# A change to a kernel

A Trainium2 kernel in raw Bass. Each change is traced through the code before it is run; then its result is given, and at the end why.

## The inputs

From the reference program:

~~~python
D_MODEL = 1024
BATCH = 1
SEQ = 1024
DEPTH = 2
N_META = 16
N_MIXERS = 2
N_CONV_LAYERS = (DEPTH + 1) // 2
N_GLA_LAYERS = DEPTH // 2
DN_ALPHA = (2 * DEPTH) ** 0.25
DN_BETA = (8 * DEPTH) ** -0.25
LN_EPS = 1e-5
RMS_EPS = 1e-6
CONV_CH = D_MODEL
CONV_TAPS = 31
CONV_IN = 3 * CONV_CH
GLA_HEADS = 4
GLA_DK = D_MODEL // 2
GLA_DV = D_MODEL
GLA_HK = GLA_DK // GLA_HEADS
GLA_HV = GLA_DV // GLA_HEADS
GLA_GATE_RANK = 16
GLA_TAU = 16.0
GLA_CHUNK = 64
GLA_IN = 2 * GLA_DK + 2 * GLA_DV + GLA_GATE_RANK
DEPTH_2 = 1
D_PLE = 256
D_MIX = D_MODEL
ATTN_HEADS = 8
HEAD_DIM = 64
D_ATTN = ATTN_HEADS * HEAD_DIM
POOL_WINDOWS = (2, 4, 8, 16)
POOL_GROUPS = len(POOL_WINDOWS)
D_POOL = D_MIX - D_ATTN
POOL_CH = D_POOL // POOL_GROUPS
D_IN = 3 * D_ATTN + ATTN_HEADS + D_POOL
D_FF = int(math.ceil(8 * D_MODEL / 3 / 256) * 256)
Q_BLOCK = 128
_drawn_inputs = setup_inputs
def setup_inputs(seed=0):
    out = dict(first_inputs(seed))
    for name, value in second_inputs(seed + 1).items():
        if name != "x":
            out[name + "_2"] = value
    return out
def setup_inputs(seed=0):
    import zlib
    import numpy as np
    out = dict(_drawn_inputs(seed))
    spreads = {}
    factors = {'conv_b_in': 8.0,
     'conv_b_dw': 8.0,
     'conv_norm_g': 8.0,
     'conv_norm_b': 8.0,
     'gla_b_a': 8.0,
     'gla_norm_g': 25.161,
     'g_ple_2': 3.591,
     'conv_b_out': 2.79}
    for name, (base, spread) in spreads.items():
        noise = np.random.default_rng([zlib.crc32(name.encode()), seed]).standard_normal(out[name].shape)
        drawn = base * np.exp(spread * noise) if base else spread * noise
        out[name] = __import__('jax').numpy.asarray(drawn.astype(out[name].dtype))
    for name, factor in factors.items():
        out[name] = (out[name] * factor).astype(out[name].dtype)
    return out
~~~

## The kernel

This version passes the check below. Parts that the changes do not touch are left out, as marked.

~~~python
from contextlib import ExitStack
import concourse.bass as bass
from concourse import mybir
ALU = mybir.AluOpType
ACT = mybir.ActivationFunctionType
F32 = mybir.dt.float32
F32R = mybir.dt.float32r
I32 = mybir.dt.int32
P = 128
D = 1024
SEQ = 1024
META = 16
T = META + SEQ
KT = D // P
NX = SEQ // P
HALF = 512
TAPS = 31
SIDE_TAPS = 7
PAD = TAPS - 1
ALPHA = 4 ** 0.25
LN_EPS = 1e-5
RMS_EPS = 1e-6
UNIT = 256
GH, GK, GV = 4, 128, 256
TAU = 16.0
# ... lines 26 to 46 stand in the diff
    def step(self, eng, ins):
        self.n += 1
        ins.then_inc(self.sem, 1)
        eng.wait_ge(self.sem, self.n)
def after(eng, sem, value, base=0):
    if value > 0:
        eng.wait_ge(sem, base + value)
def hybrid_block(nc, I, out):
    ctx = ExitStack()
    with ctx:
        base = (nc.sbuf_base + 31) // 32 * 32
        def at(name, shape, off, dt=F32):
            return nc.alloc_sbuf_tensor_at(name, shape, dt, offset=base + off)
        def sem(name):
            return ctx.enter_context(nc.semaphore(name))
        C0 = 0
        A0 = 3200
        A1 = A0 + KT * T * 4
        S0 = A0 + 2 * KT * T * 4
        SLOT = 2 * KT * UNIT * 4
        W0 = S0 + 3 * SLOT
        O0 = W0 + 16384
        Z0 = O0 + KT * T * 4
# ... lines 70 to 80 left out
        raw = at("raw", [P, KT, UNIT], W0)
        raw_z = at("raw_z", [P, KT, UNIT], Z0 + KT * (T + PAD) * 4)
        SLOTS = [S0, S0 + SLOT, S0 + 2 * SLOT, Z0, Z0 + SLOT, W0]
        wh = [at(f"wh{s}", [P, KT, UNIT], o, F32R) for s, o in enumerate(SLOTS)]
        wl = [at(f"wl{s}", [P, KT, UNIT], o + SLOT // 2, F32R) for s, o in enumerate(SLOTS)]
        wh_rows, wl_rows = [[w[:].rearrange("p k n -> p (k n)").rearrange("p (f n) -> p f n", f=2) for w in part] for part in (wh, wl)]
# ... lines 87 to 145 left out
        mix_t = at("mix_t", [P, KT, SEQ], A0)
        mo_raw = at("mo_raw", [P, KT, D], S0)
        mo_h = at("mo_h", [P, KT, D], Z0, F32R)
        mo_l_pool, mo_l_v6 = at("mo_l_pool", [P, 4, D], S0 + 2 * SLOT, F32R), at("mo_l_v6", [P, NX, 4, P], W0, F32R)
        B0 = A0 + KT * SEQ * 4
        scaled7 = [at(f"scaled7_{s}", [P, D], B0 + s * 4096) for s in range(2)]
        normed7 = [at(f"normed7_{s}", [P, D], B0 + 8192 + s * 4096) for s in range(2)]
        rows7 = [at(f"rows7_{s}", [P, D], B0 + 16384 + s * 4096) for s in range(2)]
        raw_f = at("raw_f", [P, KT, UNIT], B0 + 24576)
# ... lines 155 to 174 stand in the diff
        sq9e = at("sq9e", [P, D], O0 + 16384)
        PS = ctx.enter_context(nc.psum_tensor("PS", [P, 8, 512], F32))
        def banks(b, n, cols=None):
            return PS[:, b:b + n, :].rearrange("p b n -> p (b n)")[:, 0:cols or n * 512]
        def blocks(b):
            return PS[:, b:b + 2, :].rearrange("p b (q n) -> p (b q) n", n=P)
        h1_rows = nc.dram_tensor("h1_rows", (SEQ, D), F32, kind="Internal").ap()
        h2_rows = nc.dram_tensor("h2_rows", (SEQ, D), F32, kind="Internal").ap()
        h3_rows = nc.dram_tensor("h3_rows", (SEQ, D), F32, kind="Internal").ap()
# ... lines 184 to 190 left out
        def unit_src(w, col):
            return w[:, col:col + UNIT].rearrange("(k p) n -> p k n", p=P)
        raw_ready, unit_hi, unit_ready = sem("raw_ready"), sem("unit_hi"), sem("unit_ready")
        turned, part_hi, part_lo = sem("turned"), sem("part_hi"), sem("part_lo")
        H1, N5, N7 = 9, 18, 26
        dense_done, dense_left = sem("dense_done"), sem("dense_left")
        row_var, row_std = sem("row_var"), sem("row_std")
# ... lines 198 to 204 stand in the diff
        ROWS5, ROWS7, ROWS9 = 48, 112, 176
        H1_OUT, H2_OUT, H3_OUT, OUT = [32, 48, 48], [32, 48], [96, 112], [160, 176]
        dve_own, act_own, pool_own = Chain(sem("dve_own")), Chain(sem("act_own")), Chain(sem("pool_own"))
        raw_z_ready, raw_f_ready = sem("raw_z_ready"), sem("raw_f_ready")
        def raw_of(u):
# ... lines 210 to 214 left out
        def load_rows(sp, u, w, q):
            buf, ready, _ = raw_of(u)
            sp.dma_start(buf[:].rearrange("p k n -> p (k n)").rearrange("p (f n) -> p f n", f=2),
                         w[q * UNIT:(q + 1) * UNIT, :].rearrange("(f p) n -> p f n", p=P)).then_inc(ready, 16)
        def load_unit(sp, u):
            buf, ready, units = raw_of(u)
            if u != units[0]:
                sp.wait_ge(unit_ready, units[units.index(u) - 1] + 1)
            if u < 8:
                for s in range(2):
                    sp.dma_start(raw[:, :, s * P:(s + 1) * P], I["conv_w_in"][0][:, u * P + s * D:u * P + s * D + P]
                                       .rearrange("(k p) n -> p k n", p=P)).then_inc(raw_ready, 16)
                return
            if u < U_CO:
                src = unit_src(I["conv_w_in"][0], 2 * D + (u - 8) * UNIT)
# ... lines 230 to 232 left out
            elif u in U_GO:
                load_rows(sp, u, I["gla_w_out"][0], U_GO.index(u))
                return
            elif u < U_AQK:
                src = unit_src(I["gla_w_in"][0], (u - U_GQK if u < U_GR else U_GR - U_GQK + U_R.index(u)) * UNIT)
            elif u < U_AU:
                src = unit_src(I["w_in_2"][0], (u - U_AQK) * UNIT)
            elif u < U_AV:
                src = unit_src(I["w_in_2"][0], 3 * HALF + AH + (u - U_AU) * UNIT)
# ... lines 242 to 254 stand in the diff
            return 16 * (units.index(u) + 1 + (min(u + 1, 8) if u not in U_Z + U_F else 0))
        def unit_high(act, u, slot):
            buf, ready, _ = raw_of(u)
            act.wait_ge(ready, raw_count(u))
            nc.scalar.copy(wh[slot][:], buf[:]).then_inc(unit_hi, 1)
        def unit_low(pool, u, slot):
            pool.wait_ge(unit_hi, u + 1)
            nc.gpsimd.tensor_tensor(wl[slot][:], raw_of(u)[0][:], wh[slot][:].bitcast(F32), ALU.subtract).then_inc(unit_ready, 1)
        def split_unit(pool, u, slot):
            buf, ready, _ = raw_of(u)
            pool.wait_ge(ready, raw_count(u))
            nc.gpsimd.tensor_copy(wh[slot][:], buf[:]).then_inc(unit_hi, 1)
            unit_low(pool, u, slot)
        def split_unit_fast(dve, u, slot):
            buf, ready, _ = raw_of(u)
            dve.wait_ge(ready, raw_count(u))
            nc.vector.tensor_copy(wh[slot][:], buf[:]).then_inc(unit_hi, 1)
            dve.wait_ge(unit_hi, u + 1)
            nc.vector.tensor_tensor(wl[slot][:], buf[:], wh[slot][:].bitcast(F32), ALU.subtract).then_inc(unit_ready, 1)
        def products(terms, chunks, out_of):
            for n, (sh, sl, mh, ml) in enumerate(terms):
                for m, (s, x) in enumerate(((sh, mh), (sh, ml), (sl, mh))):
                    for c, (c0, cn) in enumerate(chunks):
                        last = nc.tensor.matmul(out_of(c, cn), s, x[:, c0:c0 + cn], start=n == 0 and m == 0,
                                                stop=n == len(terms) - 1 and m == 2)
            return last
        def channel_part(h, l, t, chunks, c, bank, x=(xh, xl)):
            c0, cn = chunks[c]
            cols = slice(t * P, (t + 1) * P)
            return products([(h[:, k, cols], l[:, k, cols], x[0][:, k, c0:c0 + cn], x[1][:, k, c0:c0 + cn]) for k in range(KT)],
                            [(0, cn)], lambda _, n: PS[:, bank + c, 0:n])
        def channel_tile(h, l, t, chunks, bank, x=(xh, xl)):
            return products([(h[:, k, t * P:(t + 1) * P], l[:, k, t * P:(t + 1) * P], x[0][:, k, :], x[1][:, k, :])
                             for k in range(KT)], chunks, lambda c, cn: PS[:, bank + c, 0:cn])
# ... lines 289 to 291 left out
        def dense_split(act_of, w_of, bank):
            return products([act_of(k) + w_of(k) for k in range(KT)], [(0, HALF), (HALF, HALF)], lambda c, cn: PS[:, bank + c, :])
        def dense_stage(act_of, w_of, bank, first=False, last=False):
            for k in range(KT):
                for half in range(2):
                    ins = nc.tensor.matmul(PS[:, bank + half, :], act_of(k), w_of(k)[:, half * HALF:(half + 1) * HALF],
                                           start=first and k == 0, stop=last and k == KT - 1)
            return ins
# ... lines 300 to 313 left out
        def inputs_sync(sp):
            rows = [(0, TAPS, I["conv_w_dw"][0]), (TAPS, 1, I["conv_b_dw"]), (TAPS + 1, 1, I["conv_norm_g"]),
# ... lines 316 to 318 left out
            for t, (c0, n) in enumerate(TILES):
                after(sp, turned, t - 3)
                src = meta_rows if t == 0 else row_tile(x_rows, t - 1)
# ... lines 322 to 370 left out
        def out_of_banks(eng_op, dst, bank, width=352, cols=T):
# ... lines 372 to 374 left out
        VEC_TAPS = TAPS - SIDE_TAPS
# ... lines 376 to 508 left out
            def low(c):
                c0, cn = CHUNKS4[c]
                dve.wait_ge(gated_hi, c + 1)
                cols = slice(c0, c0 + cn)
                nc.vector.tensor_tensor(xl[:, :, cols], fine(c), xh[:, :, cols].bitcast(F32), ALU.subtract).then_inc(gated_lo, 1)
# ... lines 514 to 549 left out
            def high(c):
                c0, cn = CHUNKS4[c]
                act.wait_ge(conv_gated, c + 1)
                nc.scalar.copy(xh[:, :, c0:c0 + cn], fine(c)).then_inc(gated_hi, 1)
# ... lines 554 to 572 left out
        QK_SLOTS = (4, 1, 0, 1)
# ... lines 574 to 652 left out
            def low(t):
                c0, n = TILES[t]
                dve.wait_ge(part_hi, H1 + t + 1)
                nc.vector.tensor_tensor(xl[:, :, c0:c0 + n], blocks(6)[:, :, 0:n],
                                        xh[:, :, c0:c0 + n].bitcast(F32), ALU.subtract).then_inc(part_lo, 1)
# ... lines 658 to 673 left out
            def high(t):
                c0, n = TILES[t]
                act.wait_ge(turned, H1 + t + 1)
                nc.scalar.copy(xh[:, :, c0:c0 + n], blocks(6)[:, :, 0:n]).then_inc(part_hi, 1)
# ... lines 678 to 832 left out
        R_STEPS = 3 * KT
# ... lines 834 to 975 left out
        def gla_vector(dve):
# ... lines 977 to 993 left out
            def exponents(c, g):
# ... lines 995 to 997 left out
                for l in GROUPS[g]:
# ... lines 999 to 1002 left out
                    last = nc.vector.tensor_tensor(e[:, :, 1, :], x[:, :, 1, :], ref, ALU.subtract)
# ... lines 1004 to 1017 left out
            for c in range(len(TILES)):
# ... lines 1019 to 1040 left out
                if c < NX:
# ... lines 1042 to 1045 left out
                    else:
                        dve.wait_ge(o_done, c)
                        for h in range(GH):
                            last = nc.vector.scalar_tensor_tensor(out=state[:, h, :], in0=state[:, h, :],
# ... lines 1050 to 1057 left out
        def gla_pool(pool):
            for c, (c0, n) in enumerate(TILES):
# ... lines 1060 to 1065 left out
                for g, group in enumerate(GROUPS):
                    pool.wait_ge(arg_exp, 2 * (c - 1) + g + 1)
                    for l in group:
                        e, ql, kl = head_blocks(level_arg(l), l), head_blocks(q, l), head_blocks(k, l)
                        nc.gpsimd.tensor_tensor(e[:, :, :, 0, :], e[:, :, :, 0, :], kl[:, :, :, 0, :], ALU.mult)
                        last = nc.gpsimd.tensor_tensor(e[:, :, :, 1, :], e[:, :, :, 1, :], ql[:, :, :, 1, :], ALU.mult)
# ... lines 1072 to 1203 left out
            def high(j):
                act.wait_ge(turned, N5 + j + 1)
                nc.scalar.copy(xh[:, :, j * P:(j + 1) * P], blocks(6)).then_inc(part_hi, 1)
# ... lines 1207 to 1225 left out
            def low(j):
                cols = slice(j * P, (j + 1) * P)
                dve.wait_ge(part_hi, N5 + j + 1)
                nc.vector.tensor_tensor(xl[:, :, cols], blocks(6), xh[:, :, cols].bitcast(F32), ALU.subtract).then_inc(part_lo, 1)
# ... lines 1230 to 1366 left out
        w_high, w_low, x_high, x_low = (sem(s) for s in ("w_high", "w_low", "x_high", "x_low"))
# ... lines 1368 to 1377 left out
        def step(s):
            turn, h = divmod(s, AH)
            return NX - 1 - turn, turn, h
# ... lines 1381 to 1675 left out
        (ff_tile, y7_std, h3_done, h3_std, n7_done) = (
            sem(s) for s in ("ff_tile", "y7_std", "h3_done", "h3_std", "n7_done"))
# ... lines 1678 to 1707 left out
        def mix_out_tensor(pe):
# ... lines 1709 to 1712 left out
            def mix_products(q, e, halves=(0, 1)):
                for k in range(4 * e, 4 * e + 4):
                    for m in range(3):
                        for half in halves:
                            ins = mix_product(q, e, k, m, half)
# ... lines 1718 to 1742 left out
            part = lambda t, c: channel_part(wh[0], wl[0], t, CHUNKS2, c, 2 * t, (xh7, xl7))
# ... lines 1744 to 1755 left out
        def mix_out_scalar(act):
            def high(j):
                act.wait_ge(turned, N7 + j + 1)
                nc.scalar.copy(xh7[:, :, block_cols(row_of(j))], blocks(6)).then_inc(part_hi, 1)
# ... lines 1760 to 1786 left out
        def mix_out_vector(dve):
# ... lines 1788 to 1792 left out
            def low(j):
                cols = block_cols(row_of(j))
                dve.wait_ge(part_hi, N7 + j + 1)
                nc.vector.tensor_tensor(xl7[:, :, cols], blocks(6), xh7[:, :, cols].bitcast(F32), ALU.subtract)\
                    .then_inc(part_lo, 1)
            for j in range(NX):
# ... lines 1799 to 1802 left out
                nc.vector.scalar_tensor_tensor(out=y[:], in0=banks(half_bank(j, 1), 2), scalar=mix_ss[:, j, 1:2], in1=y[:],
                                               op0=ALU.mult, op1=ALU.add).then_inc(dense_left, 1)
# ... lines 1805 to 1810 left out
                nc.vector.tensor_tensor(x[:], x[:], y[:], ALU.add).then_inc(h3_done, 1)
# ... lines 1812 to 1814 left out
                dve_own.step(dve, nc.vector.reciprocal(stat[:, 18:19], stat[:, 17:18]))
                nc.vector.scalar_tensor_tensor(out=normed7[j % 2][:], in0=rows7[j % 2][:], scalar=stat[:, 18:19],
                                               in1=gain7[1][:], op0=ALU.mult, op1=ALU.mult).then_inc(n7_done, 1)
                if j == 1:
                    inverses(NX - 1, NX)
            low(NX - 2)
            low(NX - 1)
# ... lines 1822 to 1953 stand in the diff
                sp.dma_start(rows9[s][:], row_tile(h3_rows, s)).then_inc(rows_in[s], 16)
            for j in range(NX):
                s = j % 2
                if j + 2 < NX:
                    sp.wait_ge(h4_done, j + 1)
                    sp.dma_start(rows9[s][:], row_tile(h3_rows, j + 2)).then_inc(rows_in[s], 16)
                sp.wait_ge(out_ready, j + 1)
                sp.dma_start(row_tile(out[0], j), out_row[s][:]).then_inc(rows_out[s], 16)
            for s in range(2):
# ... lines 1963 to 1970 stand in the diff
                                               ident[:])
            last.then_inc(p_turned, 1)
        def final_tensor(pe):
            def embed(j):
                after(pe, e_n, j)
                for k in range(2):
                    for half in range(2):
                        last = nc.tensor.matmul(PS[:, 6 + half, :], p_t[:, k, j * P:(j + 1) * P],
                                                w_ple_proj[:, k, half * HALF:(half + 1) * HALF], start=k == 0, stop=k == 1)
                last.then_inc(e_done, 1)
            def turn(j):
                pe.wait_ge(h4_done, j + 1)
                after(pe, act9_lo, j)
# ... lines 1984 to 1999 stand in the diff
                    turn(j + 1)
# ... lines 2001 to 2017 stand in the diff
            def high(j):
                act.wait_ge(h4_turned, j + 1)
                after(act, dense_done, j - 1, Y9)
                nc.scalar.copy(act9h[j % 2][:], blocks(4)).then_inc(act9_hi, 1)
            def embed_norm(j):
                act.wait_ge(e_done, j + 1)
                act_own.step(act, nc.scalar.activation(sq9e[:], banks(6, 2), ACT.Square, accum_out=stat[:, 3:4]))
# ... lines 2025 to 2030 left out
            for j in range(NX):
# ... lines 2032 to 2035 left out
                act.wait_ge(dense_done, Y9 + j + 1)
# ... lines 2037 to 2040 left out
        def final_vector(dve):
# ... lines 2042 to 2057 left out
            def low(j):
                dve.wait_ge(act9_hi, j + 1)
                nc.vector.tensor_tensor(act9l[j % 2][:], blocks(4), act9h[j % 2][:].bitcast(F32), ALU.subtract).then_inc(act9_lo, 1)
# ... lines 2061 to 2079 left out
        def _(sp):
# ... lines 2081 to 2091 left out
        def _(pe):
# ... lines 2093 to 2106 left out
        def _(act):
# ... lines 2108 to 2169 left out
~~~

## The check

Each version is built for the chip and then run in the instruction-level simulator with its race detector on. The run must end, and the outputs must be finite and agree with the reference within bounds. A version can fail by a data race, a semaphore race, a deadlock, NaN or inf, wrong values, a read of memory that it has not written, or a refusal by the build. The simulator fills memory that was never written with NaN and refuses most reads of bytes that still belong to an earlier tile.

## Change 1, to the kernel above

~~~diff
--- before.py
+++ after.py
@@ -26,21 +26,17 @@
 RANK = 16
 LEVELS = 7
 AH, AD = 8, 64
-FGROUPS = 11
+FPAIRS = 22
 MASKED = 1e30
 BIG = 3e38
 TILES = [(0, META)] + [(META + P * j, P) for j in range(NX)]
 CHUNKS3 = [(0, 352), (352, 352), (704, 336)]
 CHUNKS4 = [(0, 176), (176, 176), (352, 352), (704, 336)]
 CHUNKS2 = [(0, 512), (512, 512)]
-U_CONV, U_CO, U_GQK, U_GV, U_GR, U_AQK, U_AU, U_AV, U_FFN, U_END = 0, 12, 16, 20, 24, 32, 36, 38, 40, 73
+U_CONV, U_CO, U_GQK, U_GV, U_GR, U_AQK, U_AU, U_AV, U_FFN, U_END = 0, 12, 16, 20, 24, 32, 36, 38, 40, 42
 U_R, U_GO = (U_GR, U_GR + 1, U_GR + 2, U_GR + 4), (U_GR + 3, U_GR + 5, U_GR + 6, U_GR + 7)
 U_Z = (U_CO + 1, U_CO + 3, U_GQK, U_GQK + 1, U_GO[0], U_GO[1], U_GO[3])
 U_F = (U_FFN, U_FFN + 1)
-def u_gate(g):
-    return U_FFN if g == 0 else U_FFN + 2 + 3 * (g - 1)
-def u_down(g):
-    return U_FFN + 4 + 3 * g if g < FGROUPS - 1 else U_END - 1
 class Chain:
     def __init__(self, sem):
         self.sem, self.n = sem, 0
@@ -155,20 +151,26 @@
         gain7 = [at(f"gain7_{s}", [P, D], Z0 + 32768 + s * 4096) for s in range(2)]
         xh7 = at("xh7", [P, KT, SEQ], O0, F32R)
         xl7 = at("xl7", [P, KT, SEQ], A0, F32R)
-        ffh = [at(f"ffh{b}", [P, 2, SEQ], B0 + b * 16384, F32R) for b in range(2)]
-        ffl = [at(f"ffl{b}", [P, 2, SEQ], B0 + b * 16384 + 8192, F32R) for b in range(2)]
         ff_acc = at("ff_acc", [P, NX, D], Z0)
-        ff_silu = at("ff_silu", [P, 2, SEQ], Z0 + 32768)
-        ff_prod = [at(f"ff_prod{t}", [P, SEQ], W0 + 8192 + t * 4096) for t in range(2)]
-        ple_raw = at("ple_raw", [P, KT, D], O0)
-        ple_h, ple_l = at("ple_h", [P, KT, D], S0 + SLOT, F32R), at("ple_l", [P, KT, D], A0, F32R)
-        p_stage = at("p_stage", [P, NX, 2 * P], Z0 + 32768)
-        p_t = at("p_t", [P, 2, SEQ], W0 + 8192)
+        scratch = at("scratch", [P, 4, HALF], Z0 + 32768)
+        ffh, ffl = at("ffh", [P, SEQ], W0 + 8192, F32R), at("ffl", [P, SEQ], W0 + 12288, F32R)
+        dn_raw = at("dn_raw", [P, D], S0)
+        dnh, dnl = at("dnh", [P, D], S0 + 4096, F32R), at("dnl", [P, D], S0 + 8192, F32R)
+        ring4 = [at(f"ring4_{n}", [P, 4, P], S0 + 12288 + 2048 * n, F32R) for n in range(2)]
+        SUM_AT = {1: S0 + 2 * SLOT, 2: B0 + 16384, 3: B0, 4: S0 + SLOT}
+        sum_h = {n: at(f"sum{n}_h", [P, 4, HALF], o, F32R) for n, o in SUM_AT.items()}
+        sum_l = {n: at(f"sum{n}_l", [P, 4, HALF], o + 8192, F32R) for n, o in SUM_AT.items()}
+        sum_f = {n: at(f"sum{n}_f", [P, 4, HALF], o + 8192) for n, o in SUM_AT.items()}
+        ple_raw = [at("ple_raw0", [P, 4, D], B0 + 16384), at("ple_raw1", [P, 4, D], S0 + 2 * SLOT)]
+        ple_h = [at("ple_h0", [P, 4, D], B0, F32R), at("ple_h1", [P, 4, D], S0 + SLOT, F32R)]
+        ple_l = [at("ple_l0", [P, 4, D], B0 + 16384, F32R), at("ple_l1", [P, 4, D], S0 + 2 * SLOT, F32R)]
+        p_stage = at("p_stage", [P, KT, D], O0)
+        p_t = at("p_t", [P, 2, SEQ], Z0 + 32768)
         w_ple_proj = at("w_ple_proj", [P, 2, D], W0)
-        gain9 = [at(f"gain9_{s}", [P, D], B0 + 16384 + s * 4096) for s in range(2)]
-        rows9 = [at(f"rows9_{s}", [P, D], B0 + 24576 + s * 4096) for s in range(2)]
-        act9h = [at(f"act9h_{s}", [P, KT, P], S0 + s * 8192, F32R) for s in range(2)]
-        act9l = [at(f"act9l_{s}", [P, KT, P], S0 + 4096 + s * 8192, F32R) for s in range(2)]
+        gain9 = [at(f"gain9_{s}", [P, D], A0 + s * 4096) for s in range(2)]
+        rows9 = [at(f"rows9_{s}", [P, D], A0 + 8192 + s * 4096) for s in range(2)]
+        act9h = [at(f"act9h_{s}", [P, KT, P], A0 + 16384 + s * 8192, F32R) for s in range(2)]
+        act9l = [at(f"act9l_{s}", [P, KT, P], A0 + 20480 + s * 8192, F32R) for s in range(2)]
         out_row = [at(f"out_row{s}", [P, D], O0 + s * 4096) for s in range(2)]
         e_row = at("e_row", [P, D], O0 + 8192)
         sq9 = at("sq9", [P, D], O0 + 12288)
@@ -198,7 +200,7 @@
         Y5, Y7, Y9 = 9, 17, 25
         matrix_in, gain_in = sem("matrix_in"), sem("gain_in")
         matrix_hi, matrix_lo = sem("matrix_hi"), sem("matrix_lo")
-        M9 = 0
+        M9 = 4
         W9 = 16
         G5, G6, G7, G9 = 48, 96, 160, 192
         rows_in, rows_out = [sem(f"rows_in{s}") for s in range(3)], [sem(f"rows_out{s}") for s in range(3)]
@@ -242,13 +244,7 @@
             elif u < U_FFN:
                 src = unit_src(I["w_in_2"][0], 2 * HALF + (u - U_AV) * UNIT)
             else:
-                n = u - U_FFN - 2
-                if u == U_END - 1 or (n >= 0 and n % 3 == 2):
-                    g = FGROUPS - 1 if u == U_END - 1 else n // 3
-                    load_rows(sp, u, I["w_ffn_down_2"][0], g)
-                    return
-                g, up = (0, u - U_FFN) if n < 0 else (1 + n // 3, n % 3)
-                src = unit_src(I["w_ffn_up_2" if up else "w_ffn_gate_2"][0], g * UNIT)
+                src = unit_src(I["w_ffn_up_2" if u > U_FFN else "w_ffn_gate_2"][0], 0)
             sp.dma_start(buf[:], src).then_inc(ready, 16)
         def raw_count(u):
             units = raw_of(u)[2]
@@ -1822,132 +1818,349 @@
         def mix_out_pool(pool):
             for j in (1, 3):
                 unit_low(pool, U_FFN + j // 2, j // 2)
-        (gate_left, up_left, ff_hi, ff_lo, dn_tile, dn_left, acc_zero) = (
-            sem(s) for s in ("gate_left", "up_left", "ff_hi", "ff_lo", "dn_tile", "dn_left", "acc_zero"))
+        (silu_done, combined, ff_hi, ff_lo, dn_tile, dn_left, sum_made) = (
+            sem(s) for s in ("silu_done", "combined", "ff_hi", "ff_lo", "dn_tile", "dn_left", "sum_made"))
         HALVES = 2 * NX
+        OPS0, PROD0, SILU0, COMB0, TERM0 = U_FFN + 2, 4, 2, 2, sum(2 * g + 4 for g in range(4)) + NX
+        DN0 = NX
+        OP_SLOT = (0, 1, 2, 3, 4, 0, 1)
+        def ring(o):
+            n = OP_SLOT[o]
+            if n == 4:
+                return ring4[0][:], ring4[1][:]
+            return tuple(x[:, n, HALF:].rearrange("p (k n) -> p k n", k=4) for x in (xh7, xl7))
+        B11, B12, B21, B22 = (raw[:, 4 * k:4 * k + 4, n * P:(n + 1) * P] for k in range(2) for n in range(2))
+        OP_AT = (B11, B11, B21, B11, B12, B22, B21)
+        def act_part(k, n):
+            return tuple(x[:, 4 * k:4 * k + 4, n * HALF:(n + 1) * HALF] for x in (xh7, xl7))
+        ACT_OF = (lambda: act_part(0, 0), lambda: (sum_h[2], sum_l[2]), lambda: act_part(1, 0), lambda: (sum_h[1], sum_l[1]),
+                  lambda: (sum_h[3], sum_l[3]), lambda: (sum_h[4], sum_l[4]), lambda: act_part(1, 1))
+        OP_BANK = (0, 1, 0, 2, 3, 4, 5)
+        def dn_place(n, by_rows=False):
+            return divmod(n, 2) if by_rows else (n % NX, n // NX)
+        def op_ready(i, o):
+            return i * 7 + (OPS0 + o + 1)
+        def prod_done(i, o):
+            return i * 7 + (PROD0 + o + 1)
+        def silu_at(i, n):
+            return i * 3 + (SILU0 + n)
+        def comb_at(i, n):
+            return i * 9 + (COMB0 + n)
         def ffn_sync(sp):
+            def load_pair(q):
+                for n, name in enumerate(("w_ffn_gate_2", "w_ffn_up_2")):
+                    sp.dma_start(raw[:, :, n * P:(n + 1) * P], I[name][0][:, q * P:(q + 1) * P].rearrange("(k p) n -> p k n", p=P))\
+                        .then_inc(raw_ready, 16)
+            def load_down(q):
+                sp.dma_start(dn_raw[:], I["w_ffn_down_2"][0][q * P:(q + 1) * P, :]).then_inc(raw_f_ready, 16)
             sp.wait_ge(dense_done, Y7 + NX)
-            for u in range(U_FFN + 2, U_END):
-                load_unit(sp, u)
+            load_pair(2)
+            sp.wait_ge(ff_tile, 2)
+            load_down(0)
+            for q in range(1, FPAIRS):
+                sp.wait_ge(w_low, DN0 + 2 * q)
+                load_down(q)
+                if 2 <= q < FPAIRS - 1:
+                    sp.wait_ge(unit_ready, op_ready(q - 2, 6))
+                    load_pair(q + 1)
+        RAW0 = raw_count(U_AV + 1)
+        DN_RAW0 = 32
+        def pair_raw(i):
+            return i * 32 + (RAW0 + 32)
+        def down_raw(i):
+            return i * 16 + (DN_RAW0 + 48)
         def ffn_pool(pool):
-            pool.wait_ge(dense_done, Y7 + NX)
-            nc.gpsimd.memset(ff_acc[:], 0.0).then_inc(acc_zero, 1)
-            for g in range(1, FGROUPS):
-                pool.wait_ge(ff_tile, g * 4 - 2)
-                split_unit(pool, u_gate(g), 0)
-                pool.wait_ge(ff_tile, g * 4)
-                split_unit(pool, u_gate(g) + 1, 1)
-                after(pool, dn_tile, (g - 1) * HALVES)
-                split_unit(pool, u_down(g - 1), 2)
-            pool.wait_ge(ff_tile, 4 * FGROUPS)
-            split_unit(pool, u_down(FGROUPS - 1), 0)
-            for q in range(2, 4):
+            def term(i, n, out, a, b, op):
+                nc.gpsimd.tensor_tensor(out, a, b, op).then_inc(pool_own.sem, 1)
+            def term_at(i, n):
+                return i * 4 + (TERM0 + n)
+            def low(i, o):
+                pool.wait_ge(unit_hi, op_ready(i, o))
+                hi, lo = ring(o)
+                nc.gpsimd.tensor_tensor(lo, OP_AT[o], hi.bitcast(F32), ALU.subtract).then_inc(unit_ready, 1)
+            def down_low(count, half):
+                pool.wait_ge(w_high, count)
+                cols = slice(half * HALF, (half + 1) * HALF)
+                nc.gpsimd.tensor_tensor(dnl[:, cols], dn_raw[:, cols], dnh[:, cols].bitcast(F32), ALU.subtract).then_inc(w_low, 1)
+            def first_operands(i):
+                pool.wait_ge(raw_ready, pair_raw(i))
+                term(i, 1, B12, B22, B12, ALU.subtract)
+                low(i, 0)
+                pool.wait_ge(pool_own.sem, term_at(i, 1))
+                pool.wait_ge(unit_ready, op_ready(i, 0))
+                term(i, 2, B11, B12, B11, ALU.add)
+                pool.wait_ge(pool_own.sem, term_at(i, 2))
+                low(i, 1)
+            def body(i, last=False):
+                low(i, 2)
+                pool.wait_ge(unit_ready, op_ready(i, 2))
+                term(i, 3, B21, B21, B11, ALU.subtract)
+                pool.wait_ge(pool_own.sem, term_at(i, 3))
+                term(i, 4, B11, B22, B11, ALU.subtract)
+                pool.wait_ge(pool_own.sem, term_at(i, 4))
+                for o in range(3, 7):
+                    low(i, o)
+                down_low(i * 2 + (DN0 + 5), 0)
+                if not last:
+                    first_operands(i + 1)
+                down_low(i * 2 + (DN0 + 6), 1)
+            down_low(DN0 + 1, 0)
+            down_low(DN0 + 2, 1)
+            first_operands(0)
+            down_low(DN0 + 3, 0)
+            down_low(DN0 + 4, 1)
+            body(0)
+            with pool.Fori(0, FPAIRS - 4) as r:
+                body(r + 1)
+            body(FPAIRS - 3, True)
+            for q in range(4):
                 ple_low(pool, nc.gpsimd, q).then_inc(matrix_lo, 1)
         def ffn_tensor(pe):
-            def gate_up(g, gate_unit):
-                x = (xh7, xl7)
-                tile = lambda slot, t, bank: channel_tile(wh[slot], wl[slot], t, CHUNKS2, bank, x).then_inc(ff_tile, 1)
-                first = isinstance(g, int)
-                if not first:
-                    pe.wait_ge(unit_ready, gate_unit + 1)
-                    pe.wait_ge(up_left, g * 2)
-                    tile(0, 0, 0)
-                    pe.wait_ge(gate_left, g * 2)
-                    tile(0, 1, 2)
-                pe.wait_ge(unit_ready, gate_unit + 2)
-                if not first:
-                    pe.wait_ge(up_left, g * 2 - 1)
-                tile(1, 0, 4)
-                pe.wait_ge(gate_left, g * 2 + 1)
-                tile(1, 1, 0)
-            def down(g, b, down_unit, slot=2):
-                pe.wait_ge(unit_ready, down_unit + 1)
-                pe.wait_ge(ff_lo, g * 2 + 2)
-                for j in range(NX):
-                    cols = slice(j * P, (j + 1) * P)
-                    for half in range(2):
-                        pe.wait_ge(dn_left, g * HALVES + (2 * j + half + 1))
-                        n = slice(half * HALF, (half + 1) * HALF)
-                        products([(ffh[b][:, f, cols], ffl[b][:, f, cols], wh_rows[slot][:, f, n], wl_rows[slot][:, f, n]) for f in range(2)],
-                                 [(0, HALF)], lambda c, cn: PS[:, 6 + half, :]).then_inc(dn_tile, 1)
-            gate_up(0, u_gate(0))
-            with pe.Fori(0, FGROUPS // 2) as i:
-                gate_up(i * 2 + 1, i * 6 + u_gate(1))
-                down(i * 2, 0, i * 6 + u_down(0))
-                gate_up(i * 2 + 2, i * 6 + u_gate(2))
-                down(i * 2 + 1, 1, i * 6 + u_down(1))
+            def classic(slot, t, bank):
+                channel_tile(wh[slot], wl[slot], t, CHUNKS2, bank, (xh7, xl7)).then_inc(ff_tile, 1)
+            def down(p, n, by_rows=False):
+                j, half = dn_place(n, by_rows)
+                pe.wait_ge(w_low, p * 2 + (DN0 + half + 1))
+                pe.wait_ge(ff_lo, p * 2 + (1 + j // 4))
+                pe.wait_ge(dn_left, p * HALVES + (n + 1))
+                cols, rows = slice(half * HALF, (half + 1) * HALF), slice(j * P, (j + 1) * P)
+                products([(ffh[:, rows], ffl[:, rows], dnh[:, cols], dnl[:, cols])], [(0, HALF)],
+                         lambda c, cn: PS[:, 6 + n % 2, :]).then_inc(dn_tile, 1)
+            def half_product(o, part):
+                (sh, sl), (mh, ml) = ring(o), ACT_OF[o]()
+                for k in range(2 * part, 2 * part + 2):
+                    for m, (s, x) in enumerate(((sh, mh), (sh, ml), (sl, mh))):
+                        ins = nc.tensor.matmul(PS[:, OP_BANK[o], :], s[:, k, :], x[:, k, :], start=k == 0 and m == 0,
+                                               stop=k == 3 and m == 2)
+                return ins
+            def body(i, first=False):
+                n = 0
+                for o, (before, behind) in enumerate(((0, 1), (1, 1), (1, 2), (1, 2), (2, 0), (1, 1), (2, 1))):
+                    pe.wait_ge(unit_ready, op_ready(i, o))
+                    if o == 2:
+                        pe.wait_ge(silu_done, silu_at(i, 1))
+                    elif not first:
+                        pe.wait_ge(combined, comb_at(i - 1, {0: 1, 1: 2, 3: 4, 4: 5, 5: 6, 6: 8}[o]))
+                    if first and o in (1, 3, 4, 5):
+                        pe.wait_ge(matrix_lo, {1: 3, 3: 3, 4: 3, 5: 4}[o])
+                    half_product(o, 0)
+                    for _ in range(before):
+                        down(i + 1, n)
+                        n += 1
+                    half_product(o, 1).then_inc(ff_tile, 1)
+                    for _ in range(behind):
+                        down(i + 1, n)
+                        n += 1
+            pe.wait_ge(unit_ready, U_FFN + 2)
+            classic(1, 0, 4)
+            pe.wait_ge(silu_done, 1)
+            classic(1, 1, 0)
+            for n in range(HALVES):
+                down(0, n)
+            pe.wait_ge(combined, 2)
+            pe.wait_ge(silu_done, 2)
+            body(0, True)
+            with pe.Fori(0, FPAIRS - 4) as r:
+                body(r + 1)
+            body(FPAIRS - 3)
             turn_p(pe)
-            down(FGROUPS - 1, 0, u_down(FGROUPS - 1), 0)
+            for n in range(HALVES):
+                down(FPAIRS - 1, n, True)
+        A_, B_, C_, D_ = (scratch[:, n, :] for n in range(4))
+        def pair_part(q):
+            return scratch[:].rearrange("p (c e) n -> p e c n", e=2)[:, 1 - q]
         def ffn_scalar(act):
-            def group(g, b):
-                for t in range(2):
-                    act.wait_ge(ff_tile, g * 4 + t + 1)
-                    nc.scalar.activation(ff_silu[:, t, :], banks(2 * t, 2), ACT.Silu).then_inc(gate_left, 1)
-                for t in range(2):
-                    act.wait_ge(up_left, g * 2 + t + 1)
-                    nc.scalar.copy(ffh[b][:, t, :], ff_prod[t][:]).then_inc(ff_hi, 1)
-            for s in range(2):
-                act.wait_ge(rows_out[s], H3_OUT[s] + 64)
-            group(0, 0)
-            with act.Fori(0, FGROUPS // 2) as i:
-                group(i * 2 + 1, 1)
-                group(i * 2 + 2, 0)
-            act.wait_ge(matrix_in, W9 + 16)
-            for q in range(4):
-                if q == 2:
-                    act.wait_ge(dn_tile, (FGROUPS - 1) * HALVES)
-                nc.scalar.copy(ple_h[:, 2 * q:2 * q + 2, :], ple_raw[:, 2 * q:2 * q + 2, :]).then_inc(matrix_hi, 1)
+            def sum_high(n, count):
+                act.wait_ge(sum_made, count)
+                nc.scalar.copy(sum_h[n][:], sum_f[n][:]).then_inc(matrix_hi, 1)
+            def high(i, o):
+                nc.scalar.copy(ring(o)[0], OP_AT[o]).then_inc(unit_hi, 1)
+            def down_high(p, half):
+                act.wait_ge(raw_f_ready, p * 16 + (DN_RAW0 + 16))
+                cols = slice(half * HALF, (half + 1) * HALF)
+                nc.scalar.copy(dnh[:, cols], dn_raw[:, cols]).then_inc(w_high, 1)
+            def ff_high(p, half, src, need):
+                act.wait_ge(combined, need)
+                act.wait_ge(dn_tile, p * HALVES)
+                nc.scalar.copy(ffh[:, half * HALF:(half + 1) * HALF], src).then_inc(ff_hi, 1)
+            def body(i, last=False):
+                act.wait_ge(ff_tile, prod_done(i, 0))
+                act.wait_ge(ff_lo, i * 2 + 3)
+                nc.scalar.copy(A_, PS[:, 0, :]).then_inc(silu_done, 1)
+                high(i, 2)
+                if isinstance(i, int) and i == 0:
+                    sum_high(4, 4)
+                act.wait_ge(pool_own.sem, i * 4 + (TERM0 + 4))
+                for o in range(3, 7):
+                    if o == 6:
+                        act.wait_ge(ff_tile, prod_done(i, 1))
+                    high(i, o)
+                act.wait_ge(combined, comb_at(i, 1))
+                nc.scalar.activation(D_, D_, ACT.Silu).then_inc(silu_done, 1)
+                act.wait_ge(dn_tile, i * HALVES + (HALVES + NX))
+                down_high(i + 2, 0)
+                if last:
+                    ple_high(act, 0)
+                else:
+                    act.wait_ge(raw_ready, pair_raw(i + 1))
+                    act.wait_ge(ff_tile, prod_done(i, 5))
+                    high(i + 1, 0)
+                ff_high(i + 2, 0, A_, comb_at(i, 7))
+                if not last:
+                    act.wait_ge(pool_own.sem, i * 4 + (TERM0 + 6))
+                    act.wait_ge(ff_tile, prod_done(i, 6))
+                    high(i + 1, 1)
+                act.wait_ge(combined, comb_at(i, 8))
+                nc.scalar.activation(B_, B_, ACT.Silu).then_inc(silu_done, 1)
+                ff_high(i + 2, 1, C_, comb_at(i, 9))
+                down_high(i + 2, 1)
+            sum_high(1, 1)
+            sum_high(3, 2)
+            for t in range(2):
+                act.wait_ge(ff_tile, t + 1)
+                nc.scalar.activation(pair_part(t), PS[:, 2 * t:2 * t + 2, :], ACT.Silu).then_inc(silu_done, 1)
+            for half in range(2):
+                down_high(0, half)
+            sum_high(2, 3)
+            act.wait_ge(combined, 1)
+            nc.scalar.copy(ffh[:].rearrange("p (c n) -> p c n", c=2), pair_part(0)).then_inc(ff_hi, 2)
+            act.wait_ge(raw_ready, pair_raw(0))
+            act.wait_ge(ff_tile, PROD0)
+            act.wait_ge(matrix_lo, 2)
+            high(0, 0)
+            act.wait_ge(pool_own.sem, TERM0 + 2)
+            high(0, 1)
+            act.wait_ge(dn_tile, NX)
+            down_high(1, 0)
+            ff_high(1, 0, A_, COMB0)
+            ff_high(1, 1, C_, COMB0)
+            down_high(1, 1)
+            body(0)
+            with act.Fori(0, FPAIRS - 4) as r:
+                body(r + 1)
+            body(FPAIRS - 3, True)
+            ple_high(act, 1)
+        def ple_high(act, n):
+            act.wait_ge(matrix_in, W9 + 16 * (n + 1))
+            act.wait_ge(ff_tile, prod_done(FPAIRS - 3, 4 + n))
+            for q in range(2):
+                rows = slice(2 * q, 2 * q + 2)
+                nc.scalar.copy(ple_h[n][:, rows, :], ple_raw[n][:, rows, :]).then_inc(matrix_hi, 1)
         def ple_low(eng, ops, q):
             eng.wait_ge(matrix_hi, M9 + q + 1)
-            rows = slice(2 * q, 2 * q + 2)
-            return ops.tensor_tensor(ple_l[:, rows, :], ple_raw[:, rows, :], ple_h[:, rows, :].bitcast(F32), ALU.subtract)
+            n, rows = q // 2, slice(2 * (q % 2), 2 * (q % 2) + 2)
+            return ops.tensor_tensor(ple_l[n][:, rows, :], ple_raw[n][:, rows, :], ple_h[n][:, rows, :].bitcast(F32), ALU.subtract)
         def ffn_vector(dve):
             nc.vector.memset(stat[:, 88:89], 0.0).then_inc(dn_left, 2)
-            def product(g, t):
-                dve.wait_ge(ff_tile, g * 4 + t + 3)
-                dve.wait_ge(gate_left, g * 2 + t + 1)
-                if not isinstance(g, int):
-                    dve.wait_ge(ff_lo, g * 2 + t - 1)
-                nc.vector.tensor_tensor(ff_prod[t][:], ff_silu[:, t, :], banks(4 * (1 - t), 2), ALU.mult).then_inc(up_left, 1)
-            def low(g, b, t):
-                dve.wait_ge(ff_hi, g * 2 + t + 1)
-                nc.vector.tensor_tensor(ffl[b][:, t, :], ff_prod[t][:], ffh[b][:, t, :].bitcast(F32), ALU.subtract).then_inc(ff_lo, 1)
-            def add_down(g, first, last):
-                for q in range(first, last):
-                    j, half = divmod(q, 2)
-                    dve.wait_ge(dn_tile, g * HALVES + q + 1)
+            def sum_begin(n, x, y, op):
+                nc.vector.tensor_tensor(sum_f[n][:], x[0], y[0].bitcast(F32), op).then_inc(sum_made, 1)
+            def sum_rest(n, count, x, y, op):
+                dve.wait_ge(matrix_hi, count)
+                f = sum_f[n][:]
+                dve_own.step(dve, nc.vector.tensor_tensor(f, f, sum_h[n][:].bitcast(F32), ALU.subtract))
+                dve_own.step(dve, nc.vector.tensor_tensor(f, f, x[1], ALU.add))
+                nc.vector.tensor_tensor(sum_l[n][:], f, y[1].bitcast(F32), op).then_inc(matrix_lo, 1)
+            def f32(x):
+                return tuple(a.bitcast(F32) for a in x)
+            def of_sum(n):
+                return sum_h[n][:], sum_l[n][:]
+            def product(t):
+                dve.wait_ge(ff_tile, t + 3)
+                dve.wait_ge(silu_done, t + 1)
+                x = pair_part(t)
+                nc.vector.tensor_tensor(x, x, PS[:, 4 * (1 - t):4 * (1 - t) + 2, :], ALU.mult).then_inc(combined, 1)
+            def add_down(p, first, last, by_rows=False):
+                for n in range(first, last):
+                    j, half = dn_place(n, by_rows)
+                    dve.wait_ge(dn_tile, p * HALVES + (n + 1))
                     x = ff_acc[:, j, half * HALF:(half + 1) * HALF]
-                    nc.vector.tensor_tensor(x, x, PS[:, 6 + half, :], ALU.add).then_inc(dn_left, 1)
-            def group(g, b, before):
-                product(g, 0)
-                low(g, b, 0)
-                product(g, 1)
-                add_down(before, 0, 3)
-                low(g, b, 1)
-                add_down(before, 3, HALVES)
-            for t in range(2):
-                product(0, t)
-                low(0, 0, t)
-            dve.wait_ge(acc_zero, 1)
-            with dve.Fori(0, FGROUPS // 2) as i:
-                group(i * 2 + 1, 1, i * 2)
-                group(i * 2 + 2, 0, i * 2 + 1)
-            for q in range(2):
-                ple_low(dve, nc.vector, q).then_inc(matrix_lo, 1)
-            add_down(FGROUPS - 1, 0, HALVES)
+                    if isinstance(p, int) and p == 0:
+                        ins = nc.vector.tensor_copy(x, PS[:, 6 + n % 2, :])
+                    else:
+                        ins = nc.vector.tensor_tensor(x, x, PS[:, 6 + n % 2, :], ALU.add)
+                    ins.then_inc(dn_left, 1)
+            def combine(i, n, out, x, y, op=ALU.add):
+                nc.vector.tensor_tensor(out, x, y, op).then_inc(combined, 1)
+            def ff_low(p, half, src):
+                dve.wait_ge(ff_hi, p * 2 + (half + 1))
+                cols = slice(half * HALF, (half + 1) * HALF)
+                nc.vector.tensor_tensor(ffl[:, cols], src, ffh[:, cols].bitcast(F32), ALU.subtract).then_inc(ff_lo, 1)
+            def body(i):
+                first = isinstance(i, int) and i == 0
+                p = i + 1
+                if first:
+                    sum_begin(4, f32(act_part(1, 0)), of_sum(2), ALU.subtract)
+                add_down(p, 0, 4)
+                dve.wait_ge(silu_done, silu_at(i, 1))
+                dve.wait_ge(ff_tile, prod_done(i, 2))
+                combine(i, 1, D_, A_, PS[:, 0, :])
+                combine(i, 2, A_, A_, PS[:, 1, :])
+                if first:
+                    sum_rest(4, 4, f32(act_part(1, 0)), of_sum(2), ALU.subtract)
+                add_down(p, 4, 11)
+                dve.wait_ge(ff_tile, prod_done(i, 4))
+                dve.wait_ge(combined, comb_at(i, 2))
+                combine(i, 3, B_, A_, PS[:, 3, :])
+                combine(i, 4, A_, A_, PS[:, 2, :])
+                dve.wait_ge(combined, comb_at(i, 4))
+                combine(i, 5, C_, A_, PS[:, 3, :])
+                add_down(p, 11, 13)
+                dve.wait_ge(ff_tile, prod_done(i, 5))
+                dve.wait_ge(combined, comb_at(i, 5))
+                combine(i, 6, A_, A_, PS[:, 4, :])
+                dve.wait_ge(silu_done, silu_at(i, 2))
+                dve.wait_ge(combined, comb_at(i, 6))
+                combine(i, 7, A_, A_, D_, ALU.mult)
+                add_down(p, 13, HALVES)
+                dve.wait_ge(ff_tile, prod_done(i, 6))
+                combine(i, 8, B_, B_, PS[:, 5, :])
+                ff_low(i + 2, 0, A_)
+                dve.wait_ge(silu_done, silu_at(i, 3))
+                combine(i, 9, C_, C_, B_, ALU.mult)
+                dve.wait_ge(combined, comb_at(i, 9))
+                ff_low(i + 2, 1, C_)
+            x21, x22, x11 = f32(act_part(0, 1)), act_part(1, 1), act_part(0, 0)
+            sum_begin(1, x21, x22, ALU.add)
+            sum_begin(3, f32(x11), act_part(0, 1), ALU.subtract)
+            sum_rest(1, 1, x21, x22, ALU.add)
+            sum_rest(3, 2, f32(x11), act_part(0, 1), ALU.subtract)
+            for s in range(2):
+                dve.wait_ge(rows_out[s], H3_OUT[s] + 64)
+            dve.wait_ge(unit_ready, U_FFN + 2)
+            dve.wait_ge(matrix_lo, 1)
+            sum_begin(2, f32(of_sum(1)), x11, ALU.subtract)
+            product(0)
+            sum_rest(2, 3, f32(of_sum(1)), x11, ALU.subtract)
+            dve.wait_ge(ff_hi, 2)
+            nc.vector.tensor_tensor(ffl[:].rearrange("p (c n) -> p c n", c=2), pair_part(0),
+                                    ffh[:].rearrange("p (c n) -> p c n", c=2).bitcast(F32), ALU.subtract).then_inc(ff_lo, 2)
+            product(1)
+            add_down(0, 0, HALVES)
+            ff_low(1, 0, A_)
+            ff_low(1, 1, C_)
+            dve.wait_ge(matrix_lo, 3)
+            body(0)
+            with dve.Fori(0, FPAIRS - 4) as r:
+                body(r + 1)
+            body(FPAIRS - 3)
+            add_down(FPAIRS - 1, 0, HALVES, True)
         p_in = sem("p_in")
         (p_turned, p_ready, ff_std, ff_n, h4_done, h4_turned, act9_hi, act9_lo) = (
             sem(s) for s in ("p_turned", "p_ready", "ff_std", "ff_n", "h4_done", "h4_turned", "act9_hi", "act9_lo"))
         (e_done, e_std, e_n, gated9, out_ready) = (
             sem(s) for s in ("e_done", "e_std", "e_n", "gated9", "out_ready"))
         def final_sync(sp):
-            sp.wait_ge(ff_tile, 4 * FGROUPS)
-            sp.wait_ge(up_left, 2 * FGROUPS)
-            sp.dma_start(p_stage[:], I["p_2"][0, 0].rearrange("(j p) n -> p j n", p=P)).then_inc(p_in, 16)
-            sp.dma_start(ple_raw[:], I["w_ple_gate_2"][0].rearrange("(k p) n -> p k n", p=P)).then_inc(matrix_in, 16)
-            sp.wait_ge(unit_ready, U_END)
+            last = FPAIRS - 3
+            w_gate = I["w_ple_gate_2"][0].rearrange("(h k p) n -> h p k n", p=P, h=2)
+            sp.wait_ge(ff_tile, prod_done(last, 1))
+            sp.dma_start(ple_raw[0][:], w_gate[0]).then_inc(matrix_in, 16)
+            sp.wait_ge(ff_tile, prod_done(last, 2))
+            sp.dma_start(p_stage[:, :, 0:2 * P], I["p_2"][0, 0].rearrange("(j p) n -> p j n", p=P)).then_inc(p_in, 16)
+            sp.wait_ge(unit_ready, op_ready(last, 6))
             sp.dma_start(w_ple_proj[:], I["w_ple_proj_2"][0].rearrange("(k p) n -> p k n", p=P)).then_inc(gain_in, 16)
-            sp.wait_ge(dn_tile, (FGROUPS - 1) * HALVES)
+            sp.wait_ge(ff_tile, prod_done(last, 3))
+            sp.dma_start(ple_raw[1][:], w_gate[1]).then_inc(matrix_in, 16)
+            sp.wait_ge(ff_tile, prod_done(last, 6))
             for s, name in enumerate(("g_ffn_post_2", "g_ple_2")):
                 sp.dma_start(gain9[s][:], bcast_row(I[name][0], D)).then_inc(gain_in, 16)
             for s in range(2):
@@ -1963,8 +2176,7 @@
                 sp.wait_ge(rows_out[s], OUT[s] + 64)
         def turn_p(pe):
             pe.wait_ge(p_in, 16)
-            pe.wait_ge(up_left, 2 * FGROUPS)
-            pe.wait_ge(gate_left, 2 * FGROUPS)
+            pe.wait_ge(combined, comb_at(FPAIRS - 3, 5))
             for k in range(2):
                 for j in range(NX):
                     last = nc.tensor.transpose(PS[:, 2 * k + j // 4, (j % 4) * P:(j % 4 + 1) * P], p_stage[:, j, k * P:(k + 1) * P],
@@ -1984,16 +2196,16 @@
                 turn_row(ff_acc[:, j, :], P, 4).then_inc(h4_turned, 1)
             pe.wait_ge(gain_in, G9 + 48)
             pe.wait_ge(p_ready, 1)
-            pe.wait_ge(dn_left, 2 + FGROUPS * HALVES)
+            pe.wait_ge(dn_left, 2 + FPAIRS * HALVES)
             embed(0)
             turn(0)
             pe.wait_ge(matrix_lo, M9 + 4)
             pe.wait_ge(act9_hi, 1)
-            dense_stage(lambda k: act9h[0][:, k, :], lambda k: ple_h[:, k, :], 0, first=True)
-            dense_stage(lambda k: act9h[0][:, k, :], lambda k: ple_l[:, k, :], 0)
+            dense_stage(lambda k: act9h[0][:, k, :], lambda k: ple_h[k // 4][:, k % 4, :], 0, first=True)
+            dense_stage(lambda k: act9h[0][:, k, :], lambda k: ple_l[k // 4][:, k % 4, :], 0)
             turn(1)
             pe.wait_ge(act9_lo, 1)
-            dense_stage(lambda k: act9l[0][:, k, :], lambda k: ple_h[:, k, :], 0, last=True).then_inc(dense_done, 1)
+            dense_stage(lambda k: act9l[0][:, k, :], lambda k: ple_h[k // 4][:, k % 4, :], 0, last=True).then_inc(dense_done, 1)
             embed(1)
             for j in range(1, NX):
                 if j + 1 < NX:
@@ -2001,17 +2213,17 @@
                 pe.wait_ge(act9_lo, j + 1)
                 after(pe, dense_left, j - 1, Y9)
                 s = j % 2
-                dense_split(lambda k: (act9h[s][:, k, :], act9l[s][:, k, :]), lambda k: (ple_h[:, k, :], ple_l[:, k, :]), 2 * s)\
+                dense_split(lambda k: (act9h[s][:, k, :], act9l[s][:, k, :]), lambda k: (ple_h[k // 4][:, k % 4, :], ple_l[k // 4][:, k % 4, :]), 2 * s)\
                     .then_inc(dense_done, 1)
                 if j + 1 < NX:
                     embed(j + 1)
         def final_scalar(act):
             act.wait_ge(p_turned, 1)
-            act.wait_ge(ff_lo, 2 * FGROUPS)
+            act.wait_ge(ff_lo, 2 * FPAIRS)
             nc.scalar.copy(p_t[:].rearrange("p k t -> p (k t)"), banks(0, 4)).then_inc(p_ready, 1)
             act.wait_ge(matrix_lo, M9 + 4)
             def ff_norm(j):
-                act.wait_ge(dn_left, 2 + (FGROUPS - 1) * HALVES + 2 * j + 2)
+                act.wait_ge(dn_left, 2 + (FPAIRS - 1) * HALVES + 2 * j + 2)
                 after(act, ff_n, j)
                 act_own.step(act, nc.scalar.activation(sq9[:], ff_acc[:, j, :], ACT.Square, accum_out=stat[:, 0:1]))
                 nc.scalar.activation(stat[:, 1:2], stat[:, 0:1], ACT.Sqrt, scale=1 / D, bias=RMS_EPS).then_inc(ff_std, 1)
~~~

### Trace

1. The diff, in order.
 - Constants: `FPAIRS = 22`, `U_END = 42`; `u_gate` and `u_down` go.
 - Buffers: `scratch`, `ffh/ffl`, `dn_raw/dnh/dnl`, `ring4`, `sum_*`, split `ple_*`, and moved `p_stage`, `p_t`, `gain9`, `rows9`, `act9*`.
 - `M9 = 4`; `load_unit` keeps only the first gate and up units.
 - FFN on SP, Pool, PE, ACT and DVE is rewritten: seven half-size products per pair, PSUM banks 0-5, down projection in banks 6-7, semaphores `silu_done`, `combined`, `sum_made`, reused `w_high/w_low`, `matrix_*` and `pool_own`.
 - Final stage: `ple_raw` comes in two DMAs on `matrix_in`; `turn_p`, the `ple_*` indexing and the end counts change.

2. Is the algebra right? Sums: S1=A21+A22, S3=A11-A21, S2=S1-A11, S4=A12-S2. Pool terms: B12 becomes T3=B22-B12; B11 becomes T2=T3+B11; B21 becomes B21-T2=-T4; B11 becomes B22-T2=T1. Products by `OP_AT`, `ACT_OF`, `OP_BANK`: P1 bank 0, P6 bank 1, P2 bank 0 again, P5 bank 2, P7 bank 3, P3 bank 4, -P4 bank 5. Combines: D=P1+P2 (gate, first tokens), A=P1+P6, B=A+P7, A+=P5, C=A+P7 (up, second), A+=P3 (up, first), B+=-P4 (gate, second). This is the Winograd form with correct signs.

3. Trip counts: `body(0)`, 18 loop trips, `body(19)` make pairs 2..21. PE runs `down(0)`, `down(1..20)` in bodies and `down(21)`. SP loads down rows 0..21 and pairs 2, 3..21. The `before/behind` counts sum to 16. `ff_lo` ends at 2+2+40=44, as `2 * FPAIRS` asks; `dn_left` ends at 2+352.

4. PSUM reuse. o0 waits combine 1 of the previous trip, o1 combine 2, o3 combine 4, o4 combine 5, o5 combine 6, o6 combine 8; o2 waits `silu_at(i, 1)`, the copy of bank 0. Each is that bank's last reader. Down n waits `dn_left >= 16p+n+1`; with the initial 2, add n-2 is complete, so bank `6 + n % 2` is free. Before `body(0)`, `combined >= 2` and `silu_done >= 2` free banks 0-5.

5. Can it deadlock? Trip i: PE down 4,5 need adds 2,3, which DVE does first. Down 6 needs add 4, after combines 1,2, which need prod 2, already signalled. Down 11 and 12 need adds 9 and 10. Down 13 needs add 11, after combines 3-5 on prod 4. Down 15 needs add 13, after combine 7, which needs prod 5 and ACT's silu of D; of the trip's products and combines ACT needs only prod 0, prod 1 and combine 1 by then. ACT then waits 8 downs, the next pair's raw (loaded after op 6's low), prod 5, and all 16 downs. Pool's `down_low` precedes `first_operands` and its `w_high` comes from the earlier `down_high(i + 2, 0)`. No cycle appears. In trip 0, sum 4 needs `sum_high(4, 4)`, placed after `high(0, 2)`; that closes too.

6. Weight ring. Slots 0-3 lie in `xh7/xl7[:, n, HALF:]`, the A21 part. ACT waits `ff_tile >= 4` and `matrix_lo >= 2`, so the classic products and S1, S3 are done. Slot 0 reuse by o5 follows prod 0, slot 1 by o6 follows prod 1; the next trip's o0 and o1 wait prods 5 and 6. Term 3 follows `unit_ready` of op 2; term 4 waits term 3.

7. Down operands. `down_high(i+2, 0)` waits `dn_tile >= 16i+24`: eight half-0 products of pair i+1 are done. Half 1 follows `ff_high`, which waited 16(i+2). `load_down(q)` waits both lows of q-1. Same-engine ff_acc reuse is covered because down(p,n) waited on adds far past (p-1,n), the row order of the last pair included.

8. Space handovers. sum1 replaces `mo_l_pool` and sum3 the `normed7/scaled7` rows after the last `part_hi`; sum2 replaces `rows7/raw_f` after `rows_out` and `unit_ready >= U_FFN + 2`; sum4 replaces slot 1 after `ff_tile >= 4`. Does `sum_rest` read xl7 safely? It waits `matrix_hi`, raised after a later DVE instruction completed, so the lows have landed. DVE operands take at most one PSUM input, and Pool none.

9. Bases `DN0 = 8` and `TERM0 = 4+6+8+10+8 = 36` depend on `w_low` and `pool_own` counts in left-out lines; they cannot be confirmed. `raw_f_ready` starts at 32, matching two `U_F` loads.

10. Final loads. ple_raw0 sits on sum2 and waits prod 1; ple_raw1 on sum1 waits prod 3; ple_h0 on sum3 waits prod 4; ple_h1 on sum4 waits prod 5. `p_stage[:, :, 0:2 * P]` touches only token columns below 256, last used by ops 0 and 2. `gain9/rows9` wait prod 6. `turn_p` waits combine 5, the last reader of banks 0-3. Memory is well handed over.

11. What of their semaphore? `sp.dma_start(ple_raw[0][:], w_gate[0]).then_inc(matrix_in, 16)` and `sp.dma_start(ple_raw[1][:], w_gate[1]).then_inc(matrix_in, 16)` share it. ACT's `act.wait_ge(matrix_in, W9 + 16 * (n + 1))` asks 32 for n=0, from a base of 16. Must the first DMA be complete before the second is issued? Between them SP waits prod 2, `unit_ready` for op 6 and prod 3. None derives from ple_raw0: its first reader is `ple_high(act, 0)`, after all of ACT's `high(19, ...)`. No SP wait on `matrix_in` or `matrix_hi` stands between. ACT may also still be waiting for combine 1 or `dn_tile` while the second load is issued.

12. So both loads can be in flight while ACT waits for 32. The Trainium skill's DMA page says completion is not FIFO per issuing engine, and that two DMAs in flight sharing one semaphore let an earlier wait be met by the later DMA's increments. The value 32 can thus be met by the second load's counts. Other pairs escape: both DMAs of `load_pair` are awaited together at +32, and the next pair follows `unit_ready`; `load_down` follows `w_low`; `rows_in` is one semaphore per slot. The printed `gain_in` wait takes all 48; `final_vector`'s waits are left out. The old code had one ple load, so the hazard is new.

13. Weighing: products, banks, buffers and progress close on printed lines. The one printed fault is the intermediate wait on `matrix_in` with two unordered loads. It does not hinge on values, and would be reported as a semaphore race near the end of the FFN. Hidden bases are the remaining uncertainty, along with whether the detector orders two loads of one queue. The forecast is a semaphore race.

Verdict before the run: it fails with a semaphore race (chance of passing: 27 in 100).

### Result

The version failed with a semaphore race.

~~~text
SemaphoreRace: Activation (I-12677) waits for semaphore $110 matrix_in >= 32, which can be met by SP (I-577) (incremented it to 32) and also by SP (I-583) (incremented it to 48): on hardware the wait may pass after either.
~~~

## Trying a fix

Steps 11 and 12 found it: I-577 loads ple_raw[0] and raises matrix_in to 32, I-583 loads ple_raw[1] and raises it to 48, and Activation's wait for 32 in ple_high(act, 0) counts only the first. SP must see 32 before it issues the second load.

~~~diff
--- before.py
+++ after.py
@@ -2160,4 +2160,5 @@
             sp.dma_start(w_ple_proj[:], I["w_ple_proj_2"][0].rearrange("(k p) n -> p k n", p=P)).then_inc(gain_in, 16)
             sp.wait_ge(ff_tile, prod_done(last, 3))
+            sp.wait_ge(matrix_in, W9 + 16)
             sp.dma_start(ple_raw[1][:], w_gate[1]).then_inc(matrix_in, 16)
             sp.wait_ge(ff_tile, prod_done(last, 6))
~~~

The added wait puts the second load's increments after all those of the first, which Activation's wait for 32 counts; that wait then has one meaning. The first load depends on nothing behind the new wait, so no cycle arises, and no count or buffer changes. What remains is a second fault the first one hid: a gain_in wait in the left-out part of final_vector, the bases DN0 and TERM0, or a handover in the final stage. Chance of passing: 85 in 100.

The patched version passed the check.

The pass confirms that the wait on `matrix_in` for `W9 + 16` removes the reported race, with no deadlock or second fault in the simulator; the patched version was not run on a chip. It cures the fault. It gives up the overlap of the two `ple_raw` loads, and SP's later loads are issued behind the same wait. The forecast's talk of `final_vector` guesses at left-out lines. No other printed place needs mending.

## Why change 1 failed

The deciding rule stands in the Trainium skill's DMA page, and the message reports a case of it: completion is not FIFO per issuing engine, so two DMAs in flight on one semaphore can satisfy a wait meant for the earlier one. A chip could therefore copy `ple_raw[0]` before all of it has landed; not run. Before the change there was one `ple_raw` load, awaited by its full count.

The trace in hindsight. The forecast was right. Steps 11 and 12 decided it.

One clause of step 11 is false: ACT cannot still be waiting for combine 1 when the second load is issued. SP has by then waited for product 3. PE signals it after down 6, which needs add 4, and DVE does that add after combine 1. ACT may still be waiting for `dn_tile`, so the conclusion stands. The recounts hold: 16 downs per body, `ff_lo` 44, `dn_left` 354, and the printed sum of `TERM0` is 36.

Step 9 rested on left-out lines for `DN0` and `TERM0`. The patched version keeps both and passes, so the simulator accepts them. Step 13 doubted whether the detector orders two loads of one queue; the message shows that it does not do so here.

To carry over. When one DMA load is split into two on the same semaphore and the consumer waits for each part, check that the issuer waits for something that requires the first to have landed before it issues the second; otherwise give each load its own semaphore, or let the consumer wait once for the full count of both.
